# A change to a kernel

A Trainium2 kernel in raw Bass. Each change is traced through the code before it is run; then its result is given, and at the end why.

## The inputs

From the reference program:

~~~python
D_MODEL = 2048
BATCH = 1
SEQ = 256
DEPTH = 1
GLA_HEADS = 4
GLA_DK = (D_MODEL // 2) // GLA_HEADS
GLA_DV = D_MODEL // GLA_HEADS
GLA_GATE_RANK = 16
GLA_GATE_NORMALIZER = 16.0
GLA_CHUNK = 64
MLA_HEADS = 16
MLA_Q_RANK = D_MODEL // 4
MLA_KV_RANK = 512
MLA_NOPE = 128
MLA_ROPE = 64
MLA_V = 128
ROPE_THETA = 10000.0
Q_BLOCK = 128
FFN_HIDDEN = ((8 * D_MODEL // 3 + 255) // 256) * 256
NORM_EPS = 1e-6
N_MOD = 6
IN_WIDTHS = (GLA_HEADS * GLA_DK, GLA_HEADS * GLA_DK, GLA_HEADS * GLA_DV, GLA_HEADS * GLA_DV,
             GLA_GATE_RANK, MLA_Q_RANK, MLA_KV_RANK, MLA_ROPE, D_MODEL, D_MODEL)
IN_TOTAL = sum(IN_WIDTHS)
DEPTH_2 = 2
MEM_LEN = 256
HEAD_DIM = 128
MIX_W = D_MODEL
MEM_HEADS = 4
MEM_W = MEM_HEADS * HEAD_DIM
POOL_W = MIX_W - MEM_W
POOL_WINDOWS = (2, 4, 8, 16)
POOL_GROUPS = len(POOL_WINDOWS)
POOL_GC = POOL_W // POOL_GROUPS
NSA_W = MIX_W - MEM_W
NSA_HEADS = NSA_W // HEAD_DIM
NSA_KV_HEADS = 4
NSA_GROUP = NSA_HEADS // NSA_KV_HEADS
CMP_LEN = 32
def setup_inputs(seed=0):
    out = dict(first_inputs(seed))
    for name, value in second_inputs(seed + 1).items():
        if name != "x":
            out[name + "_2"] = value
    return out
def setup_inputs(seed=0):
    import zlib
    import numpy as np
    out = dict(_drawn_inputs(seed))
    spreads = {}
    factors = {'norm_mix_g': 8.0,
     'gla_onorm_g': 8.0,
     'mla_q_norm_g': 8.0,
     'mla_kv_norm_g': 8.0,
     'norm_ffn_g': 8.0,
     'mem_norm_g_2': 8.0,
     'a_pool_scale_2': 2.737,
     'kv_norm_g_2': 8.0,
     'cmp_pe_2': 4.339}
    for name, (base, spread) in spreads.items():
        noise = np.random.default_rng([zlib.crc32(name.encode()), seed]).standard_normal(out[name].shape)
        drawn = base * np.exp(spread * noise) if base else spread * noise
        out[name] = __import__('jax').numpy.asarray(drawn.astype(out[name].dtype))
    for name, factor in factors.items():
        out[name] = (out[name] * factor).astype(out[name].dtype)
    return out
~~~

## The kernel

This version passes the check below. Parts that the changes do not touch are left out, as marked.

~~~python
import math
from contextlib import ExitStack
import numpy as np
import concourse.bass as bass
from concourse import mybir
F32 = mybir.dt.float32
F32R = mybir.dt.float32r
I32 = mybir.dt.int32
ALU = mybir.AluOpType
ACT = mybir.ActivationFunctionType
AX = mybir.AxisListType
P = 128
S = 256
TT = S // P
D = 2048
DC = D // P
NT = 512
BLK = NT // P
EPS = 1e-6
GLA_H, GLA_DK, GLA_DV, RANK = 4, 256, 512, 16
LEVELS = 7
# ... lines 22 to 25 left out
MEM_H, HD = 4, 128
POOL_W, POOL_G, POOL_GC = 1536, 4, 384
NSA_H, NSA_G = 12, 4
CMP_LEN, CMP_STRIDE, CMP_HID = 32, 16, 256
NCMP = (S - CMP_LEN) // CMP_STRIDE + 1
NEG = -1e30
W_Q, W_K, W_V, W_G = 0, 1024, 2048, 4096
# ... lines 33 to 52 left out
VECTORS = {}
# ... lines 54 to 58 left out
    VECTORS[_n] = (_at, _w)
    _at += _w
VEC_W = _at
def constants():
# ... lines 63 to 91 left out
        right = i % (2 * m) >= m
        g[:, 0, l] = g[:, 1, l] = np.where(right, (s >= mid) & (s <= i), (s > i) & (s < mid)) / 16.0
        g[:, 2, l] = (s // (2 * m) == i // (2 * m)) & (s % (2 * m) < m) & right
    g[:, 0, LEVELS] = (s > i) / 16.0
    g[:, 1, LEVELS] = (s <= i) / 16.0
# ... lines 97 to 118 stand in the diff
PRODUCTS += [Product("mla_wo", 4, 4), Product("w_out", 4, 4)]
for _h, _n in enumerate(FFN_PARTS):
    PRODUCTS += [Product(f"ffn_in{_h}", 2 * _n, 4), Product(f"ffn_down{_h}", 4, _n)]
PRODUCTS += [Product("pool_u", 3, 4), Product("pool_zu", 3, 4), Product("pool_qm", 1, 4), Product("pool_zm", 1, 4),
             Product("pool_w", 4, 1, kc=3, width=POOL_GC), Product("pool_out", 4, 4),
             Product("nsa_kc", 1, 4), Product("nsa_vc", 1, 4),
             Product("nsa_ks", 1, 4), Product("nsa_vs", 1, 4, mode="N"),
             Product("nsa_kw", 1, 4), Product("nsa_vw", 1, 4, mode="N"),
             Product("cmp_k1", 1, 4, kc=8, width=CMP_HID, split=False),
             Product("cmp_k2", 1, 1, kc=2, width=HD, split=False),
             Product("cmp_v1", 1, 4, kc=8, width=CMP_HID, split=False),
             Product("cmp_v2", 1, 1, kc=2, width=HD, split=False, mode="C"),
             Product("nsa_q", 3, 4), Product("nsa_gl", 1, 1, kc=16, width=3 * NSA_H, split=False, mode="N"),
             Product("nsa_zq", 3, 4), Product("nsa_qm", 1, 4), Product("nsa_zm", 1, 4),
# ... lines 133 to 153 stand in the diff
NORMS = [Norm("mem0", DC), Norm("mem1", DC), Norm("mix", DC)]
NORMS += [Norm(f"gla{h}", GLA_DV // P, split=False) for h in range(GLA_H)]
NORMS += [Norm("cq", QR // P), Norm("ckv", KVR // P), Norm("ffn", DC), Norm("final1", DC, split=False),
          Norm("pool", DC), Norm("kv", DC), Norm("nsa", DC), Norm("final2", DC, split=False)]
N = {}
_a = _c = 0
for _i, _g in enumerate(NORMS):
    _g.k, _g.a0, _g.c0 = _i, _a, _c
    _a += _g.n // 2
    _c += _g.n * _g.split
    N[_g.name] = _g
ROPES = [("mla_kr", 1), ("mla_q0", BLK), ("mla_q1", BLK), ("nsa_ks", BLK), ("nsa_kw", BLK), ("cmp_k", 1), ("nsa_q", NSA_H)]
ROPE0 = {}
_a = 0
# ... lines 168 to 171 left out
_a = 0
for _g in NORMS:
# ... lines 174 to 177 left out
_a = 0
for _g in PRODUCTS:
    if _g.name in STEPS:
# ... lines 181 to 184 left out
class Steps:
    def __init__(self, eng, sem):
        self.eng, self.sem, self.n = eng, sem, 0
    def wait(self, ins):
        self.n += 1
        ins.then_inc(self.sem, 1)
        self.eng.wait_ge(self.sem, self.n)
def program(nc, A, out):
    with ExitStack() as ctx:
        def sem(name):
            return ctx.enter_context(nc.semaphore(name))
        base = (nc.sbuf_base + 63) // 64 * 64
        arena = ctx.enter_context(nc.sbuf_tensor("arena", [P, (nc.sbuf_usable_end - base - 64) // 4], F32))
        KB = 1024
        RAW, WHI, WLO, XB, HB, OB, BIG, SMALL = (k * KB for k in (0, 32, 48, 64, 80, 112, 144, 192))
        def at(name, off, shape, dt=F32):
            return nc.alloc_sbuf_tensor_at(name, shape, dt, offset=base + off)
        w_raw = [at(f"w_raw{i}", RAW + 8 * KB * i, [P, 2048]) for i in range(4)]
        w_hi = [at(f"w_hi{i}", WHI + 8 * KB * i, [P, 2048], F32R) for i in range(2)]
        w_lo = [at(f"w_lo{i}", WLO + 8 * KB * i, [P, 2048], F32R) for i in range(2)]
# ... lines 205 to 212 left out
        mem_k_out = at("mem_k_out", BIG + 16 * KB, [P, 2, BLK, S])
        mem_v_out = at("mem_v_out", BIG + 24 * KB, [P, 2, TT, NT])
# ... lines 215 to 232 left out
        gate_b = at("gate_b", BIG, [P, DC, S])
# ... lines 234 to 261 left out
        kc = at("kc", BIG, [P, NSA_G, S])
# ... lines 263 to 280 left out
        cols = keep("cols", [P, VEC_W])
        mod = keep("mod", [P, 6 * DC])
        gain_eff = keep("gain_eff", [P, 2, DC])
        c_act = keep("c_act", [P, DC])
        rope_cos = keep("rope_cos", [P, S])
        rope_sin = keep("rope_sin", [P, S])
        rstd = keep("rstd", [P, S])
        var = keep("var", [P, S])
# ... lines 289 to 294 stand in the diff
        tile_ps = [ctx.enter_context(nc.psum_tensor(f"tile_ps{i}", [P, 1024], F32)) for i in range(2)]
        misc_ps = [ctx.enter_context(nc.psum_tensor(f"misc_ps{i}", [P, 1024], F32)) for i in range(2)]
        bank = [misc_ps[i // 2][:, (i % 2) * 512:(i % 2 + 1) * 512] for i in range(4)]
        def cst(name):
            a, w = CONST[name]
            return const[:, a:a + w]
        def vec(name, i=0, n=1):
            a, _ = VECTORS[name]
            return cols[:, a + i:a + i + n]
        ident, ones = cst("ident"), cst("ones")
# ... lines 305 to 308 left out
        SCRATCH, SOURCE, DEST, GAIN = {}, {}, {}, {}
# ... lines 310 to 325 left out
        mem_store = [nc.dram_tensor(f"mem_store{i}", (P, 2, 1024), F32, kind="Internal").ap() for i in range(2)]
        landed = [sem(f"landed{i}") for i in range(4)]
        cut_hi = sem("cut_hi")
        cut_lo = sem("cut_lo")
# ... lines 330 to 335 stand in the diff
        ld_pos, ld_gla, ld_gk = sem("ld_pos"), sem("ld_gla"), sem("ld_gk")
        ld_mkv, st_mkv, st_out = sem("ld_mkv"), sem("st_mkv"), sem("st_out")
        vec_turned, vec_ready, c_ready = sem("vec_turned"), sem("vec_ready"), sem("c_ready")
        turned = sem("turned")
        turn_out = [sem(f"turn_out{i}") for i in range(2)]
        nm_sq, nm_acc, nm_var, nm_std = sem("nm_sq"), sem("nm_acc"), sem("nm_var"), sem("nm_std")
        nm_t, nm_hi, nm_lo, nm_plain = sem("nm_t"), sem("nm_hi"), sem("nm_lo"), sem("nm_plain")
        tab_arg, tab_ready = sem("tab_arg"), sem("tab_ready")
        rp_rot, rp_done = sem("rp_rot"), sem("rp_done")
        z_ready, z_abs, la_ready = sem("z_ready"), sem("z_abs"), sem("la_ready")
        gl_e, gl_ex, gl_qk, gl_att = sem("gl_e"), sem("gl_ex"), sem("gl_qk"), sem("gl_att")
        gl_red, gl_o, gl_out = sem("gl_red"), sem("gl_o"), sem("gl_out")
        at_s, at_masked, at_max, at_exp = sem("at_s"), sem("at_masked"), sem("at_max"), sem("at_exp")
        at_p, at_t, at_pt, at_o, at_fin = (sem(f"at_{n}") for n in ("p", "t", "pt", "o", "fin"))
        pl_t, pl_hi, pl_lo = sem("pl_t"), sem("pl_hi"), sem("pl_lo")
        zp_ready = sem("zp_ready")
        def rows(w, chunks=None):
            return w.rearrange("(c p) n -> p c n", p=P)
        w_in = rows(A["w_in"][0])
        ada_w, w_out = rows(A["ada_w"][0]), rows(A["w_out"][0])
        gla_wo, mla_wo = rows(A["gla_wo"][0]), rows(A["mla_wo"][0])
# ... lines 357 to 362 left out
        def plain(w, col):
            return lambda i, tb, g, q: (w[:, g.kc * q:g.kc * (q + 1), bass.ds(i * (g.body * NT) + col + tb * NT, NT)]
                                        if g.turns > 1 else w[:, g.kc * q:g.kc * (q + 1), col + tb * NT:col + tb * NT + NT])
# ... lines 366 to 369 left out
        def ffn_rows(part):
            c0 = sum(FFN_PARTS[:part]) * BLK
            def src(i, tb, g, q):
                cs = slice(c0 + 4 * q, c0 + 4 * q + 4)
                if g.turns > 1:
                    return ffn_down[:, cs, bass.ds(i * (g.body * NT) + tb * NT, NT)]
                return ffn_down[:, cs, tb * NT:tb * NT + NT]
# ... lines 377 to 383 stand in the diff
               "mla_kr": lambda i, tb, g, q: w_in[:, :, W_KR:W_KR + ROPE],
               "gate_b": plain(w_in, W_GB), "mla_wo": plain(mla_wo, 0), "w_out": plain(w_out, 0),
               "pool_u": plain(a_in, 0), "pool_zu": plain(a_in, POOL_W), "pool_qm": plain(a_in, 2 * POOL_W),
               "pool_zm": plain(a_in, 2 * POOL_W + MEM_H * HD),
               "pool_w": lambda i, tb, g, q: rows(A["a_w_pool_2"][0, tb]),
               "pool_out": plain(out_2[0], 0), "nsa_out": plain(out_2[1], 0),
# ... lines 390 to 405 left out
        def turns(eng, g, peel_last=False):
# ... lines 407 to 414 left out
        def per(i, n):
            return 0 if isinstance(i, int) and i == 0 else i * n
        def all_taken(eng, g):
            for b in range(2):
                n = (g.t1 - b + 1) // 2
                if n:
                    eng.wait_ge(taken[b], n)
        def tile_is_done(eng, g, i, tb):
            eng.wait_ge(piece_done, g.p0 + (tb + 1) * g.kp + per(i, g.body * g.kp))
# ... lines 424 to 429 stand in the diff
            units = []
            for h in range(HALF_H):
                r = slice(64 * (h % 2), 64 * (h % 2) + 64)
                for tt in range(TT):
                    q = slice(tt * P, tt * P + P)
# ... lines 435 to 441 left out
        def mem_units():
            return [dict(scores=[(mem_q[:, h, tt * P:tt * P + P], mem_k[:, h, :])], nk=S, scale=HD ** -0.5, add=None,
                         gate=None, mul=None, v=[mem_v[:, j, h * P:(h + 1) * P] for j in range(TT)], first=True,
                         last=True, chunk=12 + h, q=slice(tt * P, tt * P + P), z=mem_z[:, h, tt * P:tt * P + P])
                    for h in range(MEM_H) for tt in range(TT)]
        def nsa_units():
            units = []
            for h in range(NSA_H):
                g = h // (NSA_H // NSA_G)
                gv = slice(g * HD, (g + 1) * HD)
                for tt in range(TT):
# ... lines 453 to 455 left out
                    units.append(dict(common, scores=[(nsa_q[:, h, q], k_cmp[:, g * NCMP:(g + 1) * NCMP])], nk=NCMP,
                                      add=cst("cmp_add")[:, tt * NCMP:(tt + 1) * NCMP],
                                      mul=cst("cmp_mul")[:, tt * NCMP:(tt + 1) * NCMP],
                                      gate=gates[:, tt, 3 * h:3 * h + 1], v=[v_cmp[:, gv]], first=True, last=False))
                    for b, (k, v) in enumerate(((ks, vs), (kw, vw))):
                        units.append(dict(common, scores=[(nsa_q[:, h, q], k[:, g, 0:nk])], nk=nk,
                                          add=cst("causal")[:, 2 * P - nk:2 * P], mul=None,
# ... lines 463 to 476 left out
        def _(sp):
            x_in, mem_in = A["x"][0], A["mem_2"][0]
            sp.dma_start(const[:], A["const"]).then_inc(ld_const, 16)
            n_vec = 0
            for name, (at0, w) in VECTORS.items():
# ... lines 482 to 486 left out
                while done < w:
                    r, t = (at0 + done) % P, (at0 + done) // P
                    n = min(P - r, w - done)
                    sp.dma_start(vec_rows[r:r + n, t, :], v[done:done + n]).then_inc(ld_vec, 16)
                    n_vec += 1
                    done += n
# ... lines 493 to 508 stand in the diff
                                parts = [(dst[:, c], src[:, c]) for c in range(g.kc)]
                            elif name == "mla_kr":
# ... lines 511 to 526 stand in the diff
                sp.dma_start(mem_store[i][:, 1], mem_v_out[:, i].rearrange("p t n -> p (t n)")).then_inc(st_mkv, 16)
            load("gla_q")
            load("gla_k")
            load("gla_v")
            load("gla_gk")
            sp.wait_ge(nm_lo, N["mix"].c0 + DC)
            sp.dma_start(gla_const[:].rearrange("p a b c -> p (a b c)"), A["gla_const"]).then_inc(ld_gla, 16)
            sp.dma_start(gk_w[:], A["gla_gk_w"][0]).then_inc(ld_gk, 16)
            sp.dma_start(gk_b[:], A["gla_gk_b"]).then_inc(ld_gk, 16)
            for name in ("gla_g", "gate_a", "gla_wo", "mla_cq", "mla_ckv", "mla_kr", "gate_b"):
# ... lines 537 to 550 left out
            for tt in range(TT):
                for b in range(2):
                    sp.wait_ge(turn_out[b], TURNS_BEFORE_OUT + tt + 1)
                sp.dma_start(out[0, tt * P:(tt + 1) * P, :], out_rows[:, tt]).then_inc(st_out, 16)
            sp.wait_ge(st_out, 32)
            sp.wait_ge(st_mkv, 64)
        @block.gpsimd
        def _(pool):
            for i, name in enumerate(("positions", "positions_2")):
                if i:
                    pool.wait_ge(at_t, U0["mem_a"] + len(UNITS["mem_a"]))
                pool.dma_start(probs[:, 2, :].bitcast(I32), A[name].broadcast_to([P, S])).then_inc(ld_pos, 16)
        @block.tensor
        def _(pe):
            def mm(o, l, r, start, stop):
                return nc.tensor.matmul(o, l, r, start=start, stop=stop, skip_group_check=True)
            def product(name, x_hi, x_lo=None, ready=()):
                g = G[name]
                for s_, v_ in ready:
                    pe.wait_ge(s_, v_)
                for i, _ in turns(pe, g):
                    for tb in range(g.body):
                        ps, tk = psum_tile(g, tb)
                        use = (g.t0 + tb) // 2
                        if use:
                            pe.wait_ge(tk, use + per(i, g.body // 2))
                        for q in range(g.kp):
                            p = g.p0 + tb * g.kp + q
                            if g.split:
                                s_ = g.s0 + tb * g.kp + q
                                pe.wait_ge(cut_lo, s_ + 1 + per(i, g.body * g.kp))
# ... lines 582 to 589 stand in the diff
                                begin, end = k == 0, k == g.kp * g.kc - 1
                                for a, (wi, xx) in enumerate(passes):
                                    first, final = begin and a == 0, end and a == len(passes) - 1
                                    xk = xx(tb, k)
                                    if g.mode == "T":
                                        n = xk.shape[-1]
                                        pad = 1 if n == 1 else S
                                        for b in range((g.width + P - 1) // P):
                                            m = min(P, g.width - b * P)
                                            last = mm(ps[0:m, b * pad:b * pad + n], w[wi][:, c, b * P:b * P + m], xk,
                                                      first and (b * pad) % 512 == 0, final)
                                    elif g.mode == "N":
                                        for tt in range(TT):
                                            last = mm(ps[:, tt * 512:tt * 512 + g.width],
                                                      xk[:, tt * P:(tt + 1) * P], w[wi][:, c, :], first, final)
                                    else:
                                        for gg in range(NSA_G):
                                            last = mm(ps[0:NCMP, gg * HD:(gg + 1) * HD],
# ... lines 608 to 613 stand in the diff
                n = N[name]
                for j in range(n.n // 2):
                    pe.wait_ge(nm_sq, n.a0 + j + 1)
                    if j == 0 and n.k:
                        pe.wait_ge(nm_var, n.k)
                    for e in range(2):
                        last = mm(bank[0][:, 0:S], ones, SCRATCH[name][0][:, j % 2, e * S:(e + 1) * S],
                                  j == 0 and e == 0, j == n.n // 2 - 1 and e == 1)
                    last.then_inc(nm_acc, 1)
            def rotate(name, rot, chunks):
                for j, t in enumerate(chunks):
# ... lines 625 to 627 left out
                    mm(bank[1 + k % 2][:, 0:t.shape[-1]], rot, t, True, True).then_inc(rp_rot, 1)
            def attention(name):
                us, u0, f0 = UNITS[name], U0[name], FIN0[name]
                n, fins = len(us), f0
                for s_ in range(n + 3):
                    if s_ < n:
# ... lines 634 to 636 left out
                        for e, (l, r) in enumerate(u["scores"]):
                            last = mm(bank[s_ % 2][:, 0:u["nk"]], l, r, e == 0, e == len(u["scores"]) - 1)
                        last.then_inc(at_s, 1)
                    if 0 <= s_ - 2 < n:
# ... lines 641 to 644 left out
                        for j in range(len(u["v"])):
                            k = min(P, u["nk"] - j * P)
                            last = nc.tensor.transpose(bank[2][0:k, j * P:(j + 1) * P],
                                                       probs[:, (u0 + e) % 3, j * P:j * P + k], ident)
                        last.then_inc(at_t, 1)
                    if 0 <= s_ - 3 < n:
# ... lines 651 to 654 left out
                        for j, v in enumerate(u["v"]):
                            k = min(P, u["nk"] - j * P)
                            last = mm(bank[3][:, 0:P], v, probs_t[0:k, (u0 + e) % 2, j, :],
                                      u["first"] and j == 0, u["last"] and j == len(u["v"]) - 1)
                        fins += u["last"]
                        last.then_inc(at_o, 1)
            pe.wait_ge(ld_const, 16)
            pe.wait_ge(ld_vec, 16 * N_VEC_DMA)
            for t in range(3):
                n = min(P, VEC_W - t * P)
                last = nc.tensor.transpose(bank[0][:, t * P:t * P + n], vec_rows[0:n, t, :], ident[0:n, 0:n])
            last.then_inc(vec_turned, 1)
            for k in range(8):
# ... lines 668 to 672 left out
                for c in range(4):
                    for tt in range(TT):
                        last = nc.tensor.transpose(tile_ps[k % 2][:, c * S + tt * P:c * S + (tt + 1) * P],
                                                   src[:, tt, (k % 4 * 4 + c) * P:(k % 4 * 4 + c + 1) * P], ident)
                last.then_inc(turned, 1)
            pe.wait_ge(vec_ready, 1)
# ... lines 679 to 684 stand in the diff
            product("mem_k0", *h, ready=done("mem0"))
            product("mem_v0", *h)
# ... lines 687 to 693 stand in the diff
            product("gla_v", *h)
            product("gla_gk", of(h_hi32), of(h_lo32))
            all_taken(pe, G["gla_gk"])
            pe.wait_ge(ld_gk, 32)
            for tt in range(TT):
                for e in range(2):
                    half = slice(e * 512, (e + 1) * 512)
                    mm(misc_ps[tt][:, half], gk_t[0:RANK, tt * P:(tt + 1) * P], gk_w[:, half], True, False)
                    last = mm(misc_ps[tt][:, half], ones[0:1, :], gk_b[:, half], False, True)
                last.then_inc(z_ready, 1)
            def decays(e):
# ... lines 705 to 710 left out
                for c in range(2):
                    last = mm(misc_ps[e % 2][:, c * 512:(c + 1) * 512],
                              log_a[:, tt, (2 * hd + d) * P:(2 * hd + d + 1) * P],
                              gla_const[:, tt, 4 * c:4 * c + 4, :], True, True)
                last.then_inc(gl_e, 1)
            def gla_scores(k):
# ... lines 717 to 720 left out
                for l in range(GLA_SLOTS):
                    for d in range(2):
# ... lines 723 to 726 left out
                        last = mm(tile_ps[0][:, l * P:(l + 1) * P], kk, qq, l % 4 == 0 and d == 0, d == 1)
                if tt:
                    if hd:
                        pe.wait_ge(gl_out, hd)
                    for d in range(2):
                        last = mm(tile_ps[1][:, 0:P], k_across[:, d, :], q_lev[:, d, LEVELS, :], d == 0, d == 1)
                last.then_inc(gl_att, 1)
            def gla_output(hd):
                pe.wait_ge(gl_red, 2 * hd + 2)
                for c in range(BLK):
                    v = slice(hd * GLA_DV + c * P, hd * GLA_DV + (c + 1) * P)
                    mm(tile_ps[1][:, c * S:(c + 1) * S], gla_v[:, 0, v], gla_att[:, 0:2, :], c % 2 == 0, False)
                    last = mm(tile_ps[1][:, c * S + P:(c + 1) * S], gla_v[:, 1, v], gla_att[:, 2, :], False, True)
# ... lines 740 to 826 left out
            pe.wait_ge(nm_plain, PLAIN_BEFORE["final2"] + DC)
            for k in range(4):
# ... lines 829 to 831 left out
                for c in range(8):
                    last = nc.tensor.transpose(tile_ps[k % 2][:, c * P:(c + 1) * P],
                                               x[:, k % 2 * 8 + c, k // 2 * P:(k // 2 + 1) * P], ident)
                last.then_inc(turned, 1)
        @block.scalar
# ... lines 837 to 858 stand in the diff
                            take(i, tb, g, ps, tk)
            def copy_to(dst, func=ACT.Copy, scale=1.0, pre=()):
                def take(i, tb, g, ps, tk):
                    for s_, v_ in pre:
# ... lines 863 to 871 left out
                    f(d, src, func, scale=scale).then_inc(tk, 1)
# ... lines 873 to 895 left out
            def attention(name):
                us, u0 = UNITS[name], U0[name]
                n = len(us)
                for s_ in range(n + 2):
# ... lines 900 to 905 left out
                    if 0 <= s_ - 2 < n:
# ... lines 907 to 912 left out
                        f(probs_t[0:r, k % 2, 0:nv, :], bank[2][0:r, 0:nv * P].rearrange("p (a b) -> p a b", a=nv),
                          ACT.Copy).then_inc(at_pt, 1)
            def tables(k):
                act.wait_ge(tab_arg, k + 1)
                f(rope_sin[:], probs[:, 1, :], ACT.Sin).then_inc(tab_ready, 1)
                f(rope_cos[:], probs[:, 0, :], ACT.Sin, scale=-1.0, bias=half_pi).then_inc(tab_ready, 1)
            for k in range(8):
                if k % 2 == 0:
                    act.wait_ge(turned, k + 1)
                    dst = x if k >= 4 else mem_t
                    f(dst[:, k % 4 * 4:k % 4 * 4 + 4, :], tile_ps[0][:].rearrange("p (a b) -> p a b", a=4),
                      ACT.Copy).then_inc(turn_out[0], 1)
            act.wait_ge(vec_ready, 1)
            f(c_act[:], vec("c", 0, DC), ACT.Silu).then_inc(c_ready, 1)
            tables(0)
            act.wait_ge(turn_out[0], 4)
            act.wait_ge(turn_out[1], 4)
            norm("mem0")
            for li in range(2):
                if li:
# ... lines 933 to 939 stand in the diff
            product("gla_q", copy_to(pair(0), scale=GLA_DK ** -0.5, pre=stored))
            product("gla_k", copy_to(pair(2)))
            product("gla_v", copy_to(columns(gla_v)))
            product("gla_gk", copy_to(lambda i, tb, g: gk_t[0:RANK, :]))
            for tt in range(TT):
                act.wait_ge(z_ready, tt + 1)
                la = log_a[:, tt, :]
                own.wait(f(la, misc_ps[tt][:], ACT.Abs))
                own.wait(f(la, la, ACT.Exp, scale=-1.0))
# ... lines 949 to 1027 left out
            for n_, kv in enumerate("kv"):
                def hid(i, tb, g, ps, tk):
                    f(hidden[:], ps[:, 0:512].rearrange("p (a b) -> p a b", a=2)[:, :, 0:n60],
                      ACT.Silu).then_inc(tk, 1)
# ... lines 1032 to 1035 left out
            def gate_take(i, tb, g, ps, tk):
                f(gates[:], ps[:].rearrange("p (a b) -> p a b", a=2)[:, :, 0:3 * NSA_H], ACT.Sigmoid).then_inc(tk, 1)
# ... lines 1038 to 1046 left out
            for k in (0, 2):
                act.wait_ge(turned, 8 + k + 1)
                f(out_rows[:, k // 2, 0:1024], tile_ps[0][:], ACT.Copy).then_inc(turn_out[0], 1)
        @block.vector
        def _(dve):
            v = nc.vector
# ... lines 1053 to 1076 stand in the diff
                dve.wait_ge(tile_step, STEP0[g.name] + k * tb + j + 1 + per(i, k * g.body))
            def in_chunks(t, n=BLK):
                return t.rearrange("p (a b) -> p a b", a=n)
            def some(t, i, tb, g, n=BLK):
                return t[:, bass.ds(per(i, g.body * n) + tb * n, n), :]
            def split_to(i, tb, g, j, src, hi, lo, tk):
                step(i, tb, g, j, v.tensor_copy(hi, src))
                v.tensor_tensor(lo, src, f32(hi), ALU.subtract).then_inc(tk, 1)
            def norm(name):
                n = N[name]
                src, gain = SOURCE[name], GAIN[name]
                dve.wait_ge(nm_acc, n.a0 + n.n // 2)
                if n.k:
                    dve.wait_ge(nm_std, n.k)
                v.tensor_scalar(var[:], bank[0][:, 0:S], 1.0 / (n.n * P), EPS, ALU.mult, ALU.add).then_inc(nm_var, 1)
                dve.wait_ge(nm_std, n.k + 1)
                own.wait(v.reciprocal(rstd[:], rstd[:]))
                if not n.split:
                    for c in range(n.n):
                        v.scalar_tensor_tensor(DEST[name][0][:, c, :], src(c), gain[:, c:c + 1], rstd[:],
                                               ALU.mult, ALU.mult).then_inc(nm_plain, 1)
# ... lines 1098 to 1100 left out
                for c in range(n.n + 1):
# ... lines 1102 to 1106 left out
                    if c:
                        e = c - 1
                        dve.wait_ge(nm_hi, n.c0 + e + 1)
                        if shift is None:
                            ins = v.tensor_tensor(lo[:, e, :], tmp[:, e % 2, :], f32(hi[:, e, :]), ALU.subtract)
                        else:
                            ins = v.scalar_tensor_tensor(lo[:, e, :], tmp[:, e % 2, :], shift[:, e:e + 1],
# ... lines 1114 to 1174 left out
            def tables(k):
# ... lines 1176 to 1180 left out
                own.wait(v.tensor_scalar(t, a, 1.0 / (2 * math.pi), big, ALU.mult, ALU.add))
                own.wait(v.tensor_scalar(t, t, -big, None, ALU.add))
                hi = 6.28125
                mid = float(np.float32(round((2 * math.pi - hi) * 2 ** 20) / 2 ** 20))
                for c in (hi, mid, 2 * math.pi - hi - mid):
                    own.wait(v.scalar_tensor_tensor(a, t, -c, a, ALU.mult, ALU.add))
                pi = 3.1415925
                own.wait(v.tensor_scalar(a, a, pi, -pi, ALU.min, ALU.max))
                v.scalar_tensor_tensor(t, a, -1.0, a, ALU.mult, ALU.max).then_inc(tab_arg, 1)
# ... lines 1190 to 1194 left out
            v.tensor_copy(cols[:], bank[0][:, 0:VEC_W]).then_inc(vec_ready, 1)
            for k in range(8):
                if k % 2:
                    dve.wait_ge(turned, k + 1)
                    dst = x if k >= 4 else mem_t
                    v.tensor_copy(dst[:, k % 4 * 4:k % 4 * 4 + 4, :], in_chunks(tile_ps[1][:])).then_inc(turn_out[1], 1)
            dve.wait_ge(ld_const, 16)
# ... lines 1202 to 1224 stand in the diff
            product("gla_v")
            product("gla_gk")
            for tt in range(TT):
                dve.wait_ge(z_abs, tt + 1)
                v.scalar_tensor_tensor(log_a[:, tt, :], misc_ps[tt][:], 0.0, log_a[:, tt, :],
                                       ALU.min, ALU.subtract).then_inc(la_ready, 1)
            all_taken(dve, G["gla_gk"])
            for k in range(2 * GLA_H):
# ... lines 1233 to 1235 left out
                for d in range(2):
# ... lines 1237 to 1243 left out
                    v.tensor_tensor(k_lev[:, d, 0:LEVELS, :], kk.broadcast_to([P, LEVELS, P]), ex[:, 0:LEVELS, :],
                                    ALU.mult).then_inc(gl_qk, 1)
# ... lines 1246 to 1252 left out
                v.tensor_reduce(gla_att[:, 2 * tt, :], tile_ps[0][:].rearrange("p (l i) -> p i l", l=GLA_SLOTS),
                                AX.X, ALU.add).then_inc(gl_red, 1)
# ... lines 1255 to 1258 left out
            def gated(i, tb, g, ps, tk):
                dve.wait_ge(silu_ready, g.t0 - G["gla_g"].t0 + tb + 1 + per(i, g.body))
# ... lines 1261 to 1265 left out
            def gla_merge(i, tb, g, ps, tk):
                tile_is_done(dve, g, i, tb)
                m = some(merged, i, tb, g)
                v.tensor_tensor(m, m, in_chunks(ps[:]), ALU.mult).then_inc(tk, 1)
            all_taken(dve, G["gate_a"])
            product("gla_wo", gla_merge)
            product("mla_cq")
# ... lines 1273 to 1278 stand in the diff
            rotate("mla_kr", [k_rope[:, :]])
            for hf in range(2):
                product(f"mla_qn{hf}")
                product(f"mla_qr{hf}")
                rotate(f"mla_q{hf}", [mla_qr[:, c, :] for c in range(BLK)])
# ... lines 1284 to 1311 left out
            def up(i, tb, g, ps, tk):
# ... lines 1313 to 1321 left out
                s0 = STEP0[g.name] + k * (tb // 2)
# ... lines 1323 to 1431 left out
    A = {name[3:]: nc.dram_tensor(name, a.shape, mybir.dt.from_np(a.dtype), kind="ExternalInput").ap()
         for name, a in arrays.items()}
# ... lines 1434 to 1437 left out
~~~

## The check

Each version is built for the chip and then run in the instruction-level simulator with its race detector on. The run must end, and the outputs must be finite and agree with the reference within bounds. A version can fail by a data race, a semaphore race, a deadlock, NaN or inf, wrong values, a read of memory that it has not written, or a refusal by the build. The simulator fills memory that was never written with NaN and refuses most reads of bytes that still belong to an earlier tile.

## Change 1, to the kernel above

~~~diff
--- before.py
+++ after.py
@@ -97,22 +97,24 @@
     g[:, 2, LEVELS] = s == i
     return c, g.reshape(P, GLA_CONST_W)
 class Product:
-    def __init__(self, name, tiles, kp, kc=4, width=NT, split=True, mode="T", dmas=1):
+    def __init__(self, name, tiles, kp, kc=4, width=NT, split=True, mode="T", dmas=1, rider=False):
         self.name, self.tiles, self.kp, self.kc, self.width = name, tiles, kp, kc, width
-        self.split, self.mode, self.dmas = split, mode, dmas
+        self.split, self.mode, self.dmas, self.rider = split, mode, dmas, rider
+        self.slots = kp * (2 if rider and mode != "A" else 1)
         for b in (2, 4):
             if (b * kp) % 4 == 0 and tiles % b == 0:
                 break
         self.body, self.turns = (b, tiles // b) if tiles % b == 0 and (b * kp) % 4 == 0 else (tiles, 1)
-PRODUCTS = [Product("mem_k0", 1, 4), Product("mem_v0", 1, 4, mode="N"),
-            Product("mem_k1", 1, 4), Product("mem_v1", 1, 4, mode="N"),
-            Product("ada", 24, 4, split=False),
+PRODUCTS = [Product("ada0", 4, 4, split=False, mode="A", rider=True),
+            Product("mem_k0", 1, 4, rider=True), Product("mem_v0", 1, 4, mode="N", rider=True),
+            Product("mem_k1", 1, 4, rider=True), Product("mem_v1", 1, 4, mode="N", rider=True),
             Product("gla_q", 2, 4), Product("gla_k", 2, 4), Product("gla_v", 4, 4, mode="N"),
             Product("gla_gk", 1, 1, kc=16, width=RANK, split=False),
-            Product("gla_g", 4, 4), Product("gate_a", 4, 4), Product("gla_wo", 4, 4),
+            Product("gla_g", 4, 4, rider=True), Product("gate_a", 4, 4, rider=True),
+            Product("gla_wo", 4, 4, rider=True),
             Product("mla_cq", 1, 4), Product("mla_ckv", 1, 4),
             Product("mla_kr", 1, 1, kc=16, width=P, split=False, dmas=2),
-            Product("gate_b", 4, 4)]
+            Product("gate_b", 4, 4, rider=True)]
 for _h in range(2):
     PRODUCTS += [Product(f"mla_qn{_h}", 2, 1, dmas=4), Product(f"mla_qr{_h}", 1, 1, dmas=4),
                  Product(f"mla_k{_h}", 2, 1, dmas=4), Product(f"mla_v{_h}", 2, 1, mode="N", dmas=4)]
@@ -133,21 +135,28 @@
              Product("nsa_out", 4, 4)]
 G = {}
 LANDED = []
+PE_BEFORE, ADA_BEFORE = [0], [0]
 _in_slot = [0] * 4
-_p = _s = _t = 0
+_p = _s = _t = _a = 0
 for _i, _g in enumerate(PRODUCTS):
-    _g.p0, _g.s0, _g.t0 = _p, _s, _t
-    for _ in range(_g.tiles * _g.kp):
-        _in_slot[len(LANDED) % 4] += 16 * _g.dmas
+    _g.r0, _g.p0, _g.s0, _g.t0, _g.a0 = len(LANDED), _p, _s, _t, _a
+    for _k in range(_g.tiles * _g.slots):
+        _ada = _g.mode == "A" or (_g.rider and _k % 2 == 1)
+        _in_slot[len(LANDED) % 4] += 16 * (1 if _ada else _g.dmas)
         LANDED.append(_in_slot[len(LANDED) % 4])
-    _p += _g.tiles * _g.kp
-    _s += _g.tiles * _g.kp * _g.split
-    _t += _g.tiles
+        PE_BEFORE.append(PE_BEFORE[-1] + (not _ada))
+        ADA_BEFORE.append(ADA_BEFORE[-1] + _ada)
+    if _g.mode != "A":
+        _p += _g.tiles * _g.kp
+        _s += _g.tiles * _g.kp * _g.split
+        _t += _g.tiles
+    _a += _g.tiles * _g.rider
     _g.p1, _g.t1 = _p, _t
     _next = PRODUCTS[_i + 1] if _i + 1 < len(PRODUCTS) else None
     _g.ahead = bool(_g.split and _next and _next.split and (_g.turns == 1 or _next.dmas == 1))
     _g.first_ahead = _i > 0 and PRODUCTS[_i - 1].ahead
     G[_g.name] = _g
+ADA_TILES = _a
 class Norm:
     def __init__(self, name, n, split=True):
         self.name, self.n, self.split = name, n, split
@@ -289,6 +298,8 @@
         probs = keep("probs", [P, 3, S])
         probs_t = keep("probs_t", [P, 2, TT, P])
         stats = keep("stats", [P, 16])
+        ada_acc = [probs[:, 0:2, :].rearrange("p a b -> p (a b)"),
+                   probs_t[:].rearrange("p a b c -> p (a b c)")]
         gates = keep("gates", [P, TT, 3 * NSA_H])
         k_rope = keep("k_rope", [P, S])
         assert small[0] <= (nc.sbuf_usable_end - base), small
@@ -330,6 +341,9 @@
         piece_done = sem("piece_done")
         taken = [sem(f"taken{i}") for i in range(2)]
         silu_ready = sem("silu_ready")
+        ada_step = sem("ada_step")
+        ada_done = sem("ada_done")
+        ada_sum = sem("ada_sum")
         tile_step = sem("tile_step")
         act_step, dve_step = sem("act_step"), sem("dve_step")
         ld_const, ld_vec, ld_x, ld_mem = sem("ld_const"), sem("ld_vec"), sem("ld_x"), sem("ld_mem")
@@ -377,7 +391,7 @@
             return src
         SRC = {"mem_k0": plain(mem_kv[0], 0), "mem_v0": plain(mem_kv[0], NT),
                "mem_k1": plain(mem_kv[1], 0), "mem_v1": plain(mem_kv[1], NT),
-               "ada": plain(ada_w, 0), "gla_q": plain(w_in, W_Q), "gla_k": plain(w_in, W_K),
+               "gla_q": plain(w_in, W_Q), "gla_k": plain(w_in, W_K),
                "gla_v": plain(w_in, W_V), "gla_g": plain(w_in, W_G), "gate_a": plain(w_in, W_GA),
                "gla_gk": lambda i, tb, g, q: w_in[:, :, W_GK:W_GK + RANK],
                "gla_wo": plain(gla_wo, 0), "mla_cq": plain(w_in, W_CQ), "mla_ckv": plain(w_in, W_CKV),
@@ -424,6 +438,10 @@
         def last_taken(eng, g, i, tb):
             t = g.t0 + tb - 1
             eng.wait_ge(taken[t % 2], t // 2 + 1 + per(i, g.body // 2))
+        def ring(g, tb, q):
+            return g.r0 + tb * g.slots + q * (g.slots // g.kp)
+        def ring_ada(g, tb, q):
+            return ring(g, tb, q) + (g.mode != "A")
         def psum_tile(g, tb):
             return tile_ps[(g.t0 + tb) % 2], taken[(g.t0 + tb) % 2]
         def mla_units(hf):
@@ -493,16 +511,32 @@
             assert n_vec == N_VEC_DMA
             sp.dma_start(mem_rows[:], mem_in.rearrange("(t p) d -> p t d", p=P)).then_inc(ld_mem, 16)
             sp.dma_start(x_rows[:], x_in.rearrange("(t p) d -> p t d", p=P)).then_inc(ld_x, 16)
+            def free_slot(g, i, r):
+                if r < 4:
+                    return
+                for s_, before, n in ((piece_done, PE_BEFORE, g.body * g.kp), (ada_done, ADA_BEFORE, g.body * g.kp * g.rider)):
+                    value = before[r - 3]
+                    if g.turns > 1:
+                        value = max(value, before[r - 3 + g.body * g.slots] - n)
+                    if value:
+                        sp.wait_ge(s_, value + per(i, n))
+            def load_ada(g, i, tb, q):
+                r = ring_ada(g, tb, q)
+                col = bass.ds(per(i, g.body * NT) + (g.a0 + tb) * NT, NT)
+                sp.dma_start(w_raw[r % 4][:].rearrange("p (c n) -> p c n", c=4),
+                             ada_w[:, 4 * q:4 * q + 4, col]).then_inc(landed[r % 4], 16)
             def load(name):
                 g = G[name]
                 for i, _ in turns(sp, g):
                     for tb in range(g.body):
                         for q in range(g.kp):
-                            p = g.p0 + tb * g.kp + q
-                            if p >= 4:
-                                sp.wait_ge(piece_done, p - 3 + per(i, g.body * g.kp))
+                            free_slot(g, i, ring(g, tb, q))
+                            if g.mode == "A":
+                                load_ada(g, i, tb, q)
+                                continue
+                            slot = ring(g, tb, q) % 4
                             src = SRC[name](i, tb, g, q)
-                            dst = w_raw[p % 4][:, 0:g.kc * g.width].rearrange("p (c n) -> p c n", c=g.kc)
+                            dst = w_raw[slot][:, 0:g.kc * g.width].rearrange("p (c n) -> p c n", c=g.kc)
                             parts = [(dst, src)]
                             if len(src.shape) == 4:
                                 dst = dst.rearrange("p c (h e) -> p c h e", h=src.shape[2])
@@ -511,16 +545,18 @@
                                 parts = [(dst[:, :, k * ROPE:(k + 1) * ROPE], src) for k in range(2)]
                             assert len(parts) == g.dmas
                             for d_, s_ in parts:
-                                sp.dma_start(d_, s_).then_inc(landed[p % 4], 16)
+                                sp.dma_start(d_, s_).then_inc(landed[slot], 16)
+                            if g.rider:
+                                free_slot(g, i, ring(g, tb, q) + 1)
+                                load_ada(g, i, tb, q)
             def mem_kv_load(i, name, after):
                 sp.wait_ge(piece_done, G[after].p1)
                 if i == 0:
                     sp.wait_ge(st_mkv, 64)
                 sp.dma_start(mem_k[:].rearrange("p h n -> p (h n)"), mem_store[i][:, 0]).then_inc(ld_mkv, 16)
                 sp.dma_start(mem_v[:].rearrange("p t n -> p (t n)"), mem_store[i][:, 1]).then_inc(ld_mkv, 16)
-            for name in ("mem_k0", "mem_v0", "mem_k1", "mem_v1"):
+            for name in ("ada0", "mem_k0", "mem_v0", "mem_k1", "mem_v1"):
                 load(name)
-            load("ada")
             all_taken(sp, G["mem_v1"])
             for i in range(2):
                 sp.dma_start(mem_store[i][:, 0], mem_k_out[:, i].rearrange("p h n -> p (h n)")).then_inc(st_mkv, 16)
@@ -582,8 +618,9 @@
                                 slots = [w_hi[s_ % 2], w_lo[s_ % 2]]
                                 passes = [(0, x_hi), (1, x_hi), (0, x_lo)]
                             else:
-                                pe.wait_ge(landed[p % 4], LANDED[p] + per(i, 16 * g.body * g.kp // 4))
-                                slots, passes = [w_raw[p % 4]], [(0, x_hi)] + ([(0, x_lo)] if x_lo else [])
+                                r = ring(g, tb, q)
+                                pe.wait_ge(landed[r % 4], LANDED[r] + per(i, 16 * g.body * g.slots // 4))
+                                slots, passes = [w_raw[r % 4]], [(0, x_hi)] + ([(0, x_lo)] if x_lo else [])
                             w = [t[:, 0:g.kc * g.width].rearrange("p (c n) -> p c n", c=g.kc) for t in slots]
                             for c in range(g.kc):
                                 k = q * g.kc + c
@@ -608,6 +645,15 @@
                                                       xk[:, gg * NCMP:(gg + 1) * NCMP], w[wi][:, c, :],
                                                       first and gg == 0, final)
                             last.then_inc(piece_done, 1)
+                        if g.rider:
+                            ada_total(g, i, tb)
+            def ada_total(g, i, tb):
+                a = g.a0 + tb
+                pe.wait_ge(ada_done, 4 * (a + 1) + per(i, 4 * g.body))
+                for b in range(BLK):
+                    last = mm(bank[3][:, bass.ds(per(i, BLK * g.body) + BLK * a + b, 1)],
+                              ada_acc[a % 2][:, b * P:(b + 1) * P], ones[:, 0:1], True, True)
+                last.then_inc(ada_sum, 1)
             def of(t, c0=0):
                 return lambda tb, k: t[:, c0 + k, :]
             def norm(name):
@@ -679,6 +725,8 @@
             for b in range(2):
                 pe.wait_ge(turn_out[b], 4)
             norm("mem0")
+            for tb in range(G["ada0"].tiles):
+                ada_total(G["ada0"], 0, tb)
             h = (of(h_hi), of(h_lo))
             o = (of(o_hi), of(o_lo))
             done = lambda n: [(nm_lo, N[n].c0 + N[n].n)]
@@ -687,7 +735,6 @@
             norm("mem1")
             product("mem_k1", *h, ready=done("mem1"))
             product("mem_v1", *h)
-            product("ada", lambda tb, k: c_act[:, k:k + 1], ready=[(c_ready, 1)])
             norm("mix")
             product("gla_q", *h, ready=done("mix"))
             product("gla_k", *h)
@@ -837,22 +884,22 @@
         def _(act):
             own = Steps(act, act_step)
             f = nc.scalar.activation
-            def cut(g, i, s_, p):
-                act.wait_ge(landed[p % 4], LANDED[p] + per(i, 16 * g.body * g.kp // 4))
+            def cut(g, i, s_, p, r):
+                act.wait_ge(landed[r % 4], LANDED[r] + per(i, 16 * g.body * g.slots // 4))
                 if s_ >= 2:
                     act.wait_ge(piece_done, p - 1 + per(i, g.body * g.kp))
-                f(w_hi[s_ % 2][:], w_raw[p % 4][:], ACT.Copy).then_inc(cut_hi, 1)
+                f(w_hi[s_ % 2][:], w_raw[r % 4][:], ACT.Copy).then_inc(cut_hi, 1)
             def product(name, take=None):
                 g = G[name]
                 if g.split and not g.first_ahead:
-                    cut(g, 0, g.s0, g.p0)
+                    cut(g, 0, g.s0, g.p0, g.r0)
                 for i, last in turns(act, g, peel_last=g.split and not g.ahead):
                     for tb in range(g.body):
                         if g.split:
                             for q in range(1, g.kp + 1):
                                 e = tb * g.kp + q
                                 if not (e == g.body * g.kp and last and not g.ahead):
-                                    cut(g, i, g.s0 + e, g.p0 + e)
+                                    cut(g, i, g.s0 + e, g.p0 + e, g.r0 + e * (g.slots // g.kp))
                         if take:
                             ps, tk = psum_tile(g, tb)
                             tile_is_done(act, g, i, tb)
@@ -933,7 +980,6 @@
                     norm("mem1")
                 product(f"mem_k{li}", copy_to(lambda i, tb, g, li=li: mem_k_out[:, li]))
                 product(f"mem_v{li}", copy_to(lambda i, tb, g, li=li: mem_v_out[:, li]))
-            product("ada")
             norm("mix")
             stored = [(st_mkv, 64)]
             pair = lambda c0: (lambda i, tb, g: qk[:, bass.ds(per(i, 2 * g.body) + 2 * tb, 2), c0:c0 + 2, :])
@@ -1053,24 +1099,54 @@
             own = Steps(dve, dve_step)
             def f32(t):
                 return t.bitcast(F32)
-            def cut(g, i, s_, p):
+            def cut(g, i, s_, p, r):
                 dve.wait_ge(cut_hi, s_ + 1 + per(i, g.body * g.kp))
-                v.tensor_tensor(w_lo[s_ % 2][:], w_raw[p % 4][:], f32(w_hi[s_ % 2][:]),
+                v.tensor_tensor(w_lo[s_ % 2][:], w_raw[r % 4][:], f32(w_hi[s_ % 2][:]),
                                 ALU.subtract).then_inc(cut_lo, 1)
             def product(name, take=None):
                 g = G[name]
                 if g.split and not g.first_ahead:
-                    cut(g, 0, g.s0, g.p0)
+                    cut(g, 0, g.s0, g.p0, g.r0)
                 for i, last in turns(dve, g, peel_last=g.split and not g.ahead):
                     for tb in range(g.body):
                         if g.split:
                             for q in range(1, g.kp + 1):
+                                if g.rider:
+                                    ada_piece(g, i, tb, q - 1)
                                 e = tb * g.kp + q
                                 if not (e == g.body * g.kp and last and not g.ahead):
-                                    cut(g, i, g.s0 + e, g.p0 + e)
+                                    cut(g, i, g.s0 + e, g.p0 + e, g.r0 + e * (g.slots // g.kp))
                         if take:
                             ps, tk = psum_tile(g, tb)
                             take(i, tb, g, ps, tk)
+            def ada_piece(g, i, tb, q):
+                a, r = g.a0 + tb, ring_ada(g, tb, q)
+                w = w_raw[r % 4][:].rearrange("p (c n) -> p c n", c=4)
+                acc = ada_acc[a % 2]
+                dve.wait_ge(landed[r % 4], LANDED[r] + per(i, 16 * g.body * g.slots // 4))
+                if q == 0 and a >= 2:
+                    dve.wait_ge(ada_sum, a - 1 + per(i, g.body))
+                for c in range(4):
+                    k = 4 * q + c
+                    if k == 0:
+                        ins = v.tensor_scalar(acc, w[:, c, :], c_act[:, 0:1], None, ALU.mult)
+                    else:
+                        if c == 0:
+                            dve.wait_ge(ada_done, 4 * a + q + per(i, 4 * g.body))
+                        else:
+                            dve.wait_ge(ada_step, 12 * a + 3 * q + c + per(i, 12 * g.body))
+                        ins = v.scalar_tensor_tensor(acc, w[:, c, :], c_act[:, k:k + 1], acc, ALU.mult, ALU.add)
+                    if c < 3:
+                        ins.then_inc(ada_step, 1)
+                    else:
+                        ins.then_inc(ada_done, 1)
+            def take_mod(a0, a1):
+                dve.wait_ge(ada_sum, a1)
+                m = slice(BLK * a0, BLK * a1)
+                own.wait(v.tensor_tensor(mod[:, m], bank[3][:, m], vec("ada_b", 0, 6 * DC)[:, m], ALU.add))
+            def gain(name, k, part):
+                own.wait(v.scalar_tensor_tensor(gain_eff[:, k, :], mod[:, part * DC:(part + 1) * DC], 1.0,
+                                                vec(name, 0, DC), ALU.add, ALU.mult))
             def step(i, tb, g, j, ins):
                 ins.then_inc(tile_step, 1)
                 k = STEPS[g.name]
@@ -1202,23 +1278,22 @@
             tables(0)
             dve.wait_ge(turn_out[0], 4)
             dve.wait_ge(turn_out[1], 4)
+            dve.wait_ge(c_ready, 1)
+            for tb in range(2):
+                for q in range(4):
+                    ada_piece(G["ada0"], 0, tb, q)
             norm("mem0")
+            for tb in range(2, 4):
+                for q in range(4):
+                    ada_piece(G["ada0"], 0, tb, q)
             for li in range(2):
                 if li:
                     dve.wait_ge(piece_done, G["mem_v0"].p1)
                     norm("mem1")
                 product(f"mem_k{li}")
                 product(f"mem_v{li}")
-            def ada_take(i, tb, g, ps, tk):
-                tile_is_done(dve, g, i, tb)
-                a = VECTORS["ada_b"][0]
-                v.tensor_tensor(mod[:, bass.ds(per(i, 4 * g.body) + 4 * tb, 4)], ps[:, 0:4],
-                                cols[:, bass.ds(per(i, 4 * g.body) + a + 4 * tb, 4)], ALU.add).then_inc(tk, 1)
-            product("ada", ada_take)
-            all_taken(dve, G["ada"])
-            for k, (name, part) in enumerate((("norm_mix_g", 1), ("norm_ffn_g", 4))):
-                own.wait(v.scalar_tensor_tensor(gain_eff[:, k, :], mod[:, part * DC:(part + 1) * DC], 1.0,
-                                                vec(name, 0, DC), ALU.add, ALU.mult))
+            take_mod(0, 2 * DC // BLK)
+            gain("norm_mix_g", 0, 1)
             norm("mix")
             product("gla_q")
             product("gla_k")
@@ -1273,6 +1348,8 @@
             product("mla_ckv")
             product("mla_kr")
             product("gate_b")
+            take_mod(2 * DC // BLK, ADA_TILES)
+            gain("norm_ffn_g", 1, 4)
             all_taken(dve, G["mla_kr"])
             norm("cq")
             norm("ckv")
~~~

### Trace

1. Hunks in order.
- Product gets `rider` and `slots`. `ada` becomes `ada0` (4 tiles, mode "A"), and 8 other products become riders.
- The table loop adds `r0`, `a0`, `PE_BEFORE`, `ADA_BEFORE`, and counts `LANDED` per ring slot.
- `ada_acc` aliases `probs[:, 0:2]` and `probs_t`.
- Semaphores `ada_step`, `ada_done`, `ada_sum` are new.
- `SRC` drops `ada`; `ring`, `ring_ada` and `psum_tile` stand together.
- SP: `free_slot` and `load_ada` are new, and `load` uses ring slots of `w_raw`. `ada0` is loaded first.
- PE: landed waits use the ring; `ada_total` writes `bank[3]`; the old ada product goes.
- ACT: `cut` takes `r`; `product("ada")` goes.
- DVE: `cut` takes `r`; `ada_piece`, `take_mod`, `gain` are new; the old `ada_take` block and its `all_taken` go.

2. Tables. `ada0` has tiles 4, kp 4. For b=2, `(b * kp) % 4 == 0` is 8 % 4 = 0 and 4 % 2 = 0, so body is 2 and turns is 2. Its slots are 4, since mode is "A". Its ring entries are r = 0..15 and `ADA_BEFORE[j]` = j for j up to 16. `mem_k0` has tiles 1, so body 1, turns 1, slots 8, with r0 = 16. The four mem products end at ring 48. Ada tiles: 4 + 4 + 4·4 = 24, which covers the 96 columns of `mod`. The counts agree.

3. Rider rings in a loop. `gla_g` has body 2, turns 2, slots 8: 16 ring entries per trip, four per slot, 64 increments, which matches `16 * g.body * g.slots // 4`. The cut ahead takes r0 + e·2; at e = 8 that is r0 + 16, the next trip's first entry. `gate_b` precedes a product with dmas 4 and has turns 2, so `ahead` is False. This closes.

4. PSUM `bank[3]`. It is `misc_ps[1][:, 512:1024]`. Question: does the `gla_gk` z matmul destroy sums before they are read? `take_mod(0, 8)` waits `ada_sum` 8 and reads columns 0..31 before DVE's `norm("mix")`, and PE reaches z only after `product("gla_q", ready=done("mix"))`. Tiles 8..23 are summed from `gla_g` onwards, in columns 32..95. Each sum is a single matmul with start and stop, so the Trainium skill's rule that a clear of written-bits leaves data untouched keeps the earlier columns. Closed for the first part; the users between `gla_g` and `gate_b` are partly left out.

5. Accumulator chain. In `ada_piece`, tile a, piece q, op c waits `ada_step` 12a + 3q + c, three counted ops per piece; piece q > 0 waits `ada_done` 4a + q. For a=1, q=2, c=1: 12 + 6 + 1 = 19, and ops before it are 12 + 6 + 1 = 19. Correct. Reuse of `ada_acc[a % 2]` waits `ada_sum` a − 1; for a=2 that is 1, tile 0 summed. PE sums tiles in order after `norm("mem0")`, while DVE runs tiles 0 and 1 before its norm and 2 and 3 after, so no cycle is seen here.

6. Ring reuse by SP. `load("ada0")` runs `for i, _ in turns(sp, g)`, two trips, with `tb` in 0..1 and q in 0..3. The call is `free_slot(g, i, ring(g, tb, q))`, and `ring` does not contain i: r = 0 + 4·tb + q, so r is 0..7 on both trips.
Trip 0: r = 0..3 return at once, filling slots 0..3. r = 4 takes `before[1]` = 1; turns > 1 gives max(1, `before[9]` − 8) = 1, so it waits `ada_done` 1. r = 7 waits `ada_done` 4. These are right.

7. Trip 1 of the same loop: the real pieces are 8..15, at columns i·1024 onward. Piece 8 enters with r = 0. Question: does some line wait for piece 4, which sits in slot 0, to be consumed? The first statement is
`if r < 4: return`.
It tests r alone, so r = 0..3 return with no wait on trip 1 too, whether `turns` gives a register or a Python integer. `load_ada` then issues `w_raw[0]` ← piece 8, and likewise pieces 9, 10, 11 into slots 1, 2, 3. The required value for piece 8 is `ada_done` 5; the last wait SP performed is 4 (before piece 7). Only at r = 4 on trip 1 does it wait 1 + 8 = 9.
The old code guarded by `p >= 4` too, but its first product was `mem_k0` with one trip, so p < 4 was never revisited. Now the first product loops.

8. Consequence. After `ada_done` reaches 4, SP issues piece 7 and, directly after it, pieces 8 to 11. DVE's piece 4 read is `landed[0]` ≥ 32, then four ops on `w_raw[0]`. Piece 8 is a 1 MiB write to that same tensor with no order against those reads. Pieces 7 and 11 write `w_raw[3]` with nothing between them, and the Trainium skill says DMAs through one queue are not ordered and that only the full completion semaphore gives order. The two also share `landed[3]`: the wait for 32 can be met partly by piece 11's increments, a shared-semaphore fault beside the memory one. The hazard arises on every schedule.

9. Accumulator alias at start. As printed, DVE's `tables(0)` ends with `v.scalar_tensor_tensor(t, a, ...).then_inc(tab_arg, 1)`. ACT then runs `f(rope_sin[:], probs[:, 1, :], ACT.Sin)` and reads `probs[:, 0, :]` for the cosine. DVE next waits `turn_out` and `c_ready`; ACT raises `c_ready` before its `tables(0)`. Then `ada_piece(G["ada0"], 0, 0, 0)` writes `ada_acc[0]`, which is `probs[:, 0:2]`. No printed line makes DVE wait `tab_ready` there. The lines 1190 to 1194 are left out, and one of them could be such a wait; the printed ones give none. A second data race is likely, and it would be met even earlier.

10. Other places. `ada_piece` operands are SBUF with a `[P, 1]` scalar `c_act` and start at partition 0, so they are legal on the Vector engine. `take_mod` has one PSUM input and one SBUF input, which is allowed. The stationary operand of `ada_total` is fp32 `ada_acc` with a one-column output; legal. The removed `all_taken(dve, G["ada"])` was for `mod`, replaced by `own.wait` in `take_mod`.

11. Weighing. The ring fault of steps 6 to 8 depends only on printed lines and is certain: unordered writes into `w_raw` against reads and other DMAs. The `probs` overwrite points to the same class. A semaphore race and wrong values stand behind it. The forecast is that the race detector will report a data race first.

Verdict before the run: it fails with a data race (chance of passing: 4 in 100).

### Result

The version failed with a data race.

~~~text
RaceCondition: Single-core race (core 0)
WRITE(w_raw0_49) without proper synchronization with prior op READ(w_raw0_49) which is DVE instruction #32, but this WRITE is only synchronized with DVE instructions through #31. The current op is SDMA packets on HWDGE queue of SP (qSPDynamicHW) engines 0,1,2,3,4,5,6,7,8,9,10,11,12,13,14,15 (#27 on engine 0).
Prior Instruction I-19858 : DVE TensorScalarPtr wait:S[landed0]>=32 out=[dt.float32@probs_t_137_set:[[512, 128], [1, 512]]] in=[dt.float32@w_raw0_49_set:[[2048, 128], [1, 512]], dt.float32@c_act_131_set:[[16, 128], [1, 1]]] op0=AluOpType.mult reverse0=False op1=AluOpType.bypass reverse1=False apply_transpose=False is_tensor_scalar_addr=False is_scalar_tensor_tensor=False is_tensor_tensor_scan=False negate_second_output=False  update:S[ada_step]++1
Current Instruction I-172 :  SP DMACopy out=[dt.float32@w_raw0_49_set:[[2048, 128], [512, 4], [1, 512]], R64[SP_bcreg0_lo:SP_bcreg0_hi]] in=[dt.float32@in_ada_w_set:R[SP_tmp_170][[12288, 128], [1572864, 4], [1, 512]], R64[SP_bcreg0_lo:SP_bcreg0_hi]] queue=qSPDynamicHW mode=Copy oob_is_err=True cce_op=AluOpType.bypass single_packet=False ant_dge_precooked=True  update:S[landed0]+=16
~~~

## Trying a fix

Steps 6 to 8 found it: DVE #32, waiting `landed0` >= 32, reads piece 4 in `w_raw0`. SP's unguarded piece 8 overwrites it, ordered only through #31 by `ada_done` 4. Unrolling mode "A" gives every piece its own ring number, hence `free_slot`'s exact wait.

~~~diff
--- before.py
+++ after.py
@@ -105,5 +105,5 @@
             if (b * kp) % 4 == 0 and tiles % b == 0:
                 break
-        self.body, self.turns = (b, tiles // b) if tiles % b == 0 and (b * kp) % 4 == 0 else (tiles, 1)
+        self.body, self.turns = (b, tiles // b) if mode != "A" and tiles % b == 0 and (b * kp) % 4 == 0 else (tiles, 1)
 PRODUCTS = [Product("ada0", 4, 4, split=False, mode="A", rider=True),
             Product("mem_k0", 1, 4, rider=True), Product("mem_v0", 1, 4, mode="N", rider=True),
~~~

`ada0` now has body 4 and turns 1, so r runs 0 to 15 and piece 8 waits for `ada_done` 5. `LANDED` and the later ring starts stay unchanged, and DVE already addresses tiles 0 to 3 with i = 0. The main remaining risk is step 9's `probs` overlap. Tile 0 wrote it before DVE #32 without a report, so a left-out wait is likely. Chance of passing: 80 in 100.

The patched version deadlocked.

~~~text
DeadlockException: Deadlock detected!
simulate(): machine quiescent with 8 timeline(s) still parked — deadlock:
  Core 0: SP waits for ACT, ACT waits for SP.
  The program has branches, so an instruction said to be still to come may never run.
  Core 0: SP is stuck at I-285 (DMACopy, kernel.py:562): taken1 (Sem108) is 1 and must be >= 2. ACT I-17385 (Activation, kernel.py:919) would add 1, but comes 2 instructions after I-17382, where ACT is stuck; 43 more instructions would add to it.
  Core 0: ACT is stuck at I-17382 (EventSemaphore, just before kernel.py:891): landed0 (Sem100) is 192 and must be >= 208. SP I-291 (DMACopy, kernel.py:548) would add 16, but comes 5 instructions after I-285, where SP is stuck; 82 more instructions would add to it.
[cut]
~~~

### A second try, on top of the first

The run shows the first fault gone: SP passed `ada0`, and a deadlock that the race hid now shows. SP at #285 sits in `all_taken(sp, G["mem_v1"])`, waiting for `taken1` 2, which ACT raises when it takes `mem_v1`'s tile. ACT is in `cut` before that take, wanting `landed0` 208. The first 48 ring entries put 12 in each slot, 12 * 16 = 192; 208 is `gla_q`'s first piece, and SP loads that only after `all_taken`. Change 1 removed `ada`, with split False, from between the two, so `mem_v1.ahead` turned True and ACT cuts ahead. With SP's order kept, that cut must again follow the take. Clearing `ahead` there restores the old boundary for ACT and DVE alike. Moving SP's load forward would bring it in front of the `mem_store` writes that `stored` guards. The cut message names no other engine.

~~~diff
--- before.py
+++ after.py
@@ -154,5 +154,5 @@
     _g.p1, _g.t1 = _p, _t
     _next = PRODUCTS[_i + 1] if _i + 1 < len(PRODUCTS) else None
-    _g.ahead = bool(_g.split and _next and _next.split and (_g.turns == 1 or _next.dmas == 1))
+    _g.ahead = bool(_g.split and _next and _next.split and (_g.turns == 1 or _next.dmas == 1) and _g.name != "mem_v1")
     _g.first_ahead = _i > 0 and PRODUCTS[_i - 1].ahead
     G[_g.name] = _g
~~~

ACT and DVE finish `mem_v1` without touching `gla_q`; ACT's take brings `taken1` to 2, SP stores and loads on, and `first_ahead` False makes `gla_q` cut its own first piece at 208. Ring numbers and cut counts stay the same. What remains unproved is everything after this point: the riders' looped waits, and `bank[3]` and the `probs` alias between `gla_g` and `gate_b`, where lines are left out. Chance of passing: 72 in 100.

The patched version passed the check.

The run confirms that both reported failures are gone; the patched version was not run on a chip. The patch cures both faults. It gives up `ada0`'s two-trip loop and the cut of `gla_q`'s first piece ahead of `mem_v1`'s take, an overlap that the first kernel did not have there either. `free_slot` still returns on `r < 4` alone, so another looping first product would need it mended. The `mem_v1` hunk ran only together with the first. Try 1's forecast about `probs` rested on left-out lines.

## Why change 1 failed

The deciding rule is that a reload must wait for the slot's last reader; it comes from the code and the message. In the first kernel `if p >= 4` was safe because `mem_k0`, the first product, ran one trip.

The second fault has its own rule: an engine may cut a product's first piece ahead only if the load of that piece does not wait for something the same engine does after the cut. In the first kernel `ada`, with split False, followed `mem_v1` and kept `ahead` False.

On a chip (not run) harm from the first fault is possible: the Trainium skill's DMA page says only a completed semaphore wait orders DMAs, and its warning on shared semaphores fits `landed[0]` here.

The trace in hindsight. The forecast was right, by the reported cause. Steps 6 and 7 decided it; their arithmetic holds, as does step 5's 19.

Step 9 is not borne out where it says "A second data race is likely, and it would be met even earlier." The reported pair comes after tile 0's writes to `probs`, and the patched version passes with the `ada_acc` alias and `tables` untouched. That claim rested on left-out lines, as the step admitted; an unprinted line likely orders the `probs` reads. Step 11 repeats it in "points to the same class". Step 8's sharing of `landed[3]` follows from the code but was not reported. Step 3 worked out `ahead` only for `gate_b`, so the trace missed the deadlock at `mem_v1`, which the first try's run then showed.

To carry over. When a looping product becomes the first in a ring of buffers, check whether a guard that exempts the first slots tests an index without the trip number, since it then exempts them on every trip.
